# A change to a kernel

A Trainium2 kernel in raw Bass. Each change is traced through the code before it is run; then its result is given, and at the end why.

## The inputs

From the reference program:

~~~python
D_MODEL = 1024
BATCH = 1
SEQ = 256
DEPTH = 2
MEM_LEN = 256
EPS = 1e-6
GLA_HEADS = 4
GLA_DV = 96
GLA_DK = 48
GLA_QK = GLA_HEADS * GLA_DK
GLA_WIDTH = GLA_HEADS * GLA_DV
GLA_GATE_RANK = 16
GLA_TAU = 16.0
GLA_CHUNK = 64
CONV_WIDTH = 256
CONV_K = 3
MLA_HEADS = 6
MLA_NOPE = 64
MLA_ROPE = 32
MLA_V = 64
MLA_Q_RANK = 256
MLA_KV_RANK = 256
MLA_WIDTH = MLA_HEADS * MLA_V
ROPE_BASE = 10000.0
Q_BLOCK = 128
D_MIX = GLA_WIDTH + CONV_WIDTH + MLA_WIDTH
MEM_HEADS = 4
MEM_HEAD_DIM = 128
MEM_INNER = MEM_HEADS * MEM_HEAD_DIM
IN_SPLITS = (GLA_QK, GLA_QK, GLA_WIDTH, GLA_GATE_RANK, GLA_WIDTH,
             CONV_WIDTH, CONV_WIDTH, CONV_WIDTH, CONV_WIDTH,
             MLA_Q_RANK, MLA_KV_RANK, MLA_ROPE, MLA_WIDTH)
IN_WIDTH = sum(IN_SPLITS)
N_A_LAYERS = DEPTH // 2
N_B_LAYERS = DEPTH - N_A_LAYERS
D_FF = 2816
RMS_EPS = 1e-6
S5_GROUP_CH = 16
S5_GROUPS = D_MODEL // S5_GROUP_CH
S5_STATE = 64
DT_MIN = 0.001
DT_MAX = 0.1
N_HEADS = 16
HEAD_DIM = D_MODEL // N_HEADS
def setup_inputs(seed=0):
    out = dict(first_inputs(seed))
    for name, value in second_inputs(seed + 1).items():
        if name != "x":
            out[name + "_2"] = value
    return out
def setup_inputs(seed=0):
    import zlib
    import numpy as np
    out = dict(_drawn_inputs(seed))
    spreads = {}
    factors = {'gla_b_gate': 8.0,
     'gla_norm': 4.701,
     'mla_q_norm': 8.0,
     'mla_kv_norm': 8.0,
     'norm_xattn': 8.0,
     'norm_mem': 8.0,
     'ffn1_norm_2': 4.89,
     'mix_norm_2': 6.037,
     'ffn2_norm_2': 5.372,
     's5_a_re_2': 64.0,
     's5_a_im_2': 2.713,
     's5_log_dt_2': 2.806,
     's5_b_re_2': 3.773,
     's5_b_im_2': 3.841,
     's5_c_re_2': 3.835,
     's5_c_im_2': 3.807,
     'kv_norm_2': 8.0,
     'k_norm_cmp_2': 31.417,
     'k_norm_slc_2': 8.0,
     'k_norm_win_2': 8.0,
     'cmp_pos_k_2': 8.0,
     'q_norm_2': 8.0,
     'cmp_pos_v_2': 8.0}
    for name, (base, spread) in spreads.items():
        noise = np.random.default_rng([zlib.crc32(name.encode()), seed]).standard_normal(out[name].shape)
        drawn = base * np.exp(spread * noise) if base else spread * noise
        out[name] = __import__('jax').numpy.asarray(drawn.astype(out[name].dtype))
    for name, factor in factors.items():
        out[name] = (out[name] * factor).astype(out[name].dtype)
    return out
~~~

## The kernel

This version passes the check below. Parts that the changes do not touch are left out, as marked.

~~~python
import math
from contextlib import ExitStack
import numpy as np
import concourse.bass as bass
from concourse import mybir
F32 = mybir.dt.float32
F32R = mybir.dt.float32r
I32 = mybir.dt.int32
U8 = mybir.dt.uint8
ALU = mybir.AluOpType
ACT = mybir.ActivationFunctionType
AX = mybir.AxisListType
P = 128
SEQ, D, DEPTH = 256, 1024, 2
T = SEQ // P
# ... lines 16 to 37 left out
GROUPS, STATE, GCH = 64, 64, 16
NJ = GROUPS // 2
# ... lines 40 to 67 left out
        self.values, self.frees, self.banks = {}, {}, {}
# ... lines 69 to 72 left out
    def done(self, sem, *labels, frees=()):
        n = self.count[sem] = self.count.get(sem, 0) + 1
        for x in labels:
            assert x not in self.seen, x
            self.seen[x] = (sem, n)
        for bank in frees:
            self.new_frees.setdefault(bank, []).append((sem, n))
        return self.sems[sem], 1
    def when(self, label):
        if not self.final:
            return self.sems["weights_used"], 1
        sem, n = self.values[label]
        return self.sems[sem], n
# ... lines 86 to 88 left out
        self.values, self.frees, self.banks = self.seen, self.new_frees, self.new_banks
        self.final = True
def build(nc, book, d, out, bias_rows):
    ctx = ExitStack()
    done, when = book.done, book.when
    with ctx:
# ... lines 95 to 113 left out
        arena = sb("arena", [P, ARENA])
# ... lines 115 to 124 left out
        def area(name, *shape, at=None):
            n = int(np.prod(shape))
            o = top[0] if at is None else at
            top[0] = o + n
            assert top[0] <= ARENA, (name, top[0])
            v = arena[:, o:o + n]
            if len(shape) == 2:
                v = v.rearrange("p (a b) -> p a b", a=shape[0])
            elif len(shape) == 3:
                v = v.rearrange("p (a b c) -> p a b c", a=shape[0], b=shape[1])
            elif len(shape) == 4:
                v = v.rearrange("p (a b c e) -> p a b c e", a=shape[0], b=shape[1], c=shape[2])
            areas[name] = (o, n)
            return v
        sm_x = area("sm_x", 2, 2, 256)
        sm_p = area("sm_p", 2, 2, 256)
        sm_t = area("sm_t", 2, 4, P)
        junk = arena[:, 0:D]
        slots2 = [(sm_x[:, i], sm_p[:, i], sm_t[:, i]) for i in range(2)]
        common = top[0]
        mix = area("mix", T, D)
# ... lines 146 to 265 left out
        def lo_parts(dve, upto):
            for u in range(conv_next["dve"], min(upto, N_UNITS)):
                s = u % RING
                dve.wait_ge(hi_ready, u + 1)
                nc.vector.tensor_tensor(w_lo[:, s, 0:size(u)], w_raw[:, s, 0:size(u)],
                                        w_hi[:, s, 0:size(u)].bitcast(F32), ALU.subtract).then_inc(lo_ready, 1)
# ... lines 272 to 287 left out
        def bank(name):
            return psum[:, book.banks.get(name, 0), :]
# ... lines 290 to 329 left out
        def dve_lift(dve, tag, n, g, first=0):
            for f in range(n // 2):
                b = bank(f"{tag}.turn{f}")
                for c in range(2):
# ... lines 334 to 340 left out
                    if g is not None:
                        ins = nc.vector.scalar_tensor_tensor(lo, pb, g[:, k:k + 1], hi, ALU.mult, ALU.subtract)
                    else:
                        ins = nc.vector.tensor_tensor(lo, pb, hi, ALU.subtract)
# ... lines 345 to 355 left out
        def dve_mean(dve, tag, i, n, width, ready):
            dve.wait_ge(*when(ready))
            nc.vector.tensor_scalar(var[:, i:i + n], ssq[:, i:i + n], 1.0 / width, EPS, ALU.mult, ALU.add
# ... lines 359 to 362 left out
        def dve_rstd(dve, tag, i, n):
# ... lines 364 to 371 left out
            nc.vector.scalar_tensor_tensor(rstd[:, i:i + n], e, 1.5, y, ALU.add, ALU.mult
# ... lines 373 to 379 left out
        def dve_residual(dve, tag, names, ready=()):
            for c, name in enumerate(names):
                lo_parts(dve, chunk_end(name) + RING - 1)
                dve.wait_ge(used, chunk_end(name))
                for t in range(T):
                    hv = h[:, t, 512 * c:512 * c + 512]
                    nc.vector.tensor_tensor(hv, hv, bank(f"{name}.t{t}"), ALU.add
# ... lines 387 to 424 left out
        def dve_max(dve, tag, j, job):
# ... lines 426 to 429 left out
            if job["bias"] is not None:
                x = slot(j, job, 0)[:, :, 0:job["nk"]]
                nc.vector.scalar_tensor_tensor(x, b, job["scale"], job["bias"], ALU.mult, ALU.add
# ... lines 433 to 535 left out
        def sp_setup(sp):
            sp.dma_start(mix[:, :, :], d["mem"][0].rearrange("(t p) n -> p t n", p=P)).then_inc(loads["x"], 16)
# ... lines 538 to 646 left out
        def dve_rope_tables(dve):
# ... lines 648 to 657 left out
            step(nc.vector.tensor_scalar(k, ang, 1 / (2 * math.pi), MAGIC, ALU.mult, ALU.add), "rope_k0")
            step(nc.vector.tensor_scalar(k, k, MAGIC, None, ALU.subtract), "rope_k")
            step(nc.vector.scalar_tensor_tensor(r, k, -c1, ang, ALU.mult, ALU.add), "rope_r1")
            step(nc.vector.scalar_tensor_tensor(r, k, -c2, r, ALU.mult, ALU.add), "rope_r2")
            step(nc.vector.scalar_tensor_tensor(r, k, -c3, r, ALU.mult, ALU.add), "rope_r3")
# ... lines 663 to 665 left out
            step(nc.vector.scalar_tensor_tensor(r, rope_cs[:, 1], math.pi / 2, k, ALU.add, ALU.add), "rope_c0")
# ... lines 667 to 670 left out
        def pe_mem_kv(pe, l):
            pe.wait_ge(loads["x"], 16 * (l + 1))
            pe_lift(pe, f"memx{l}", nat(mix), KT, lambda f: ["ident"])
# ... lines 674 to 695 left out
        def act_mem_kv(act, l):
            act_lift(act, f"memx{l}", KT, gcol[f"norm_mem{l}"])
            if l == 0:
                hi_parts(act, RING)
                act.wait_ge(loads["x"], 16)
                act_squares(act, "mem", lambda t: mix[:, t, :], 0, D, [], [])
# ... lines 702 to 761 left out
        def dve_gla_b(dve, l):
# ... lines 763 to 765 left out
            nc.vector.tensor_tensor(gz, z, bc(bgate, 1, T), ALU.add
# ... lines 767 to 774 left out
        def dve_gla_c(dve, l):
            dve.wait_ge(*when(f"gla{l}.ln"))
            dve.wait_ge(*when(f"zero_q1{l}"))
            nc.vector.scalar_tensor_tensor(gz, gz, 0.0, gm, ALU.min, ALU.subtract
# ... lines 779 to 816 left out
        def dve_gla_d(dve, l):
            dve.wait_ge(*when(f"gla{l}.gbl"))
            dve.wait_ge(*when(f"gla{l}.enb"))
            nc.vector.tensor_tensor(gbl, gbl, bank(f"gla{l}.cumb"), ALU.subtract
# ... lines 821 to 872 left out
        def dve_gla_e(dve, l):
# ... lines 874 to 882 left out
            for n in range(3):
# ... lines 884 to 886 left out
                for a in range(2):
                    for g in range(2):
# ... lines 889 to 891 left out
                        else:
                            ins = nc.vector.scalar_tensor_tensor(gst[r, n, a], gst[r, n - 1, a], gdec[r, a, n:n + 1], u(n, a, g), ALU.mult, ALU.add)
# ... lines 894 to 916 left out
        def dve_gla_f(dve, l):
# ... lines 918 to 921 left out
            nc.vector.tensor_reduce(ssq[:, i:i + 8], gsq.rearrange("p t (a k) -> p (t a) k", a=GLA_H), AX.X, ALU.add
                                    ).then_inc(*done("gla_dve", f"gla{l}.ssq"))
            dve_mean(dve, f"gla{l}", i, 8, GLA_DV, f"gla{l}.ssq")
        def pool_gla_out(pool, l):
# ... lines 926 to 931 left out
            nc.gpsimd.tensor_tensor(g8, g8, bc(gnorm, 1, 8), ALU.mult).then_inc(*done("gla_pool", f"gla{l}.o_gain1"))
            pool.wait_ge(*when(f"gla{l}.o_gain1"))
            nc.gpsimd.tensor_tensor(mix[:, :, 0:GLA_W], go, both("ggate"), ALU.mult
                                    ).then_inc(*done("gla_pool", f"gla{l}.mix"))
# ... lines 936 to 958 left out
        def dve_conv_b(dve, l):
            dve.wait_ge(*when(f"conv{l}.moved"))
            dve.wait_ge(*when(f"conv{l}.gate"))
            nc.vector.tensor_tensor(cv[:, 2], cv[:, 2], bank(f"conv{l}.b").rearrange("p (t n) -> p t n", t=T), ALU.add
                                    ).then_inc(*done("conv_dve", f"conv{l}.sum", frees=(f"conv{l}.b",)))
            dve.wait_ge(*when(f"conv{l}.sum"))
            nc.vector.tensor_tensor(mix[:, :, GLA_W:GLA_W + CW], cv[:, 2], both("cb"), ALU.mult
                                    ).then_inc(*done("conv_dve", f"conv{l}.mix"))
# ... lines 967 to 1012 left out
        def dve_mla_up(dve, l):
# ... lines 1014 to 1017 left out
            def rotate(tag, x1, x2, shape, o1, o2, ready):
# ... lines 1019 to 1030 left out
                    nc.vector.tensor_tensor(r[i], x, y, ALU.mult).then_inc(*done("mla_dve", f"{tag}.r{i}"))
                dve.wait_ge(*when(f"{tag}.r3"))
                nc.vector.tensor_tensor(o1, f[0], f[1], ALU.subtract).then_inc(*done("mla_dve", f"{tag}.o0"))
                nc.vector.tensor_tensor(o2, f[2], f[3], ALU.add).then_inc(*done("mla_dve", f"{tag}.o1"))
# ... lines 1035 to 1060 left out
        def dve_mla_out(dve, l):
            a = GLA_W + CW
            for t in range(T):
                dve.wait_ge(*when(f"mla{l}.sm.pv{3 * t + 2}"))
                nc.vector.tensor_tensor(mix[:, t, a:a + MLA_W], bank(f"mla{l}.o{t}")[:, 0:MLA_W], cols("mgate", t), ALU.mult
                                        ).then_inc(*done("mla_dve", f"mla{l}.mix{t}", frees=(f"mla{l}.o{t}",)))
        def pe_mixer(pe, l):
# ... lines 1068 to 1089 left out
            pe_lift(pe, f"mixo{l}", nat(mix), KT,
                    lambda f: [[f"gla{l}.mix"], [f"conv{l}.mix"], [f"mla{l}.mix1"], []][f])
            for c in range(2):
                pe_chunk(pe, f"out{l}.{c}", lifted=None if c else f"mixo{l}")
        def act_mixer(act, l):
# ... lines 1095 to 1098 left out
            act_norm(act, f"mix{l}", 4 + 4 * l, [f"mem{l - 1}.h11"] if l else [], ["mem.sq1"] if l == 0 else [f"norm_x{l - 1}.sq1"])
            act.wait_ge(*when(f"mix{l}.rstd"))
# ... lines 1101 to 1120 left out
        def dve_mixer(dve, l):
            dve_lift(dve, f"mixx{l}", KT, gcol[f"norm_mix{l}"])
            lo_parts(dve, chunks[f"in{l}.0"][0] + RING)
            dve_norm(dve, f"mix{l}", 4 + 4 * l)
# ... lines 1125 to 1192 left out
        def dve_mem(dve, l):
# ... lines 1194 to 1200 left out
            for t in range(T):
                dve.wait_ge(*when(f"mem{l}.ohi{t}"))
                nc.vector.tensor_tensor(x_lo[:, 0:MEM_H, t * P:(t + 1) * P], bank(f"mem{l}.o{t}").rearrange("p (a k) -> p a k", a=MEM_H),
                                        x_hi[:, 0:MEM_H, t * P:(t + 1) * P].bitcast(F32), ALU.subtract
# ... lines 1205 to 1361 left out
            hi_parts(act, u0 + 9)
            silu(0)
            hi_parts(act, u0 + 10)
            if early:
                early()
            with act.Fori(1, NFC - 1) as c:
                body(c)
            v = u0 + 4 + 6 * (NFC - 2)
            conv_next["act"] = v + 6
            hi_parts(act, v + 8)
            hidden_hi(NFC - 1)
            hi_parts(act, v + 10)
            silu(NFC - 1)
            hi_parts(act, v + 12)
            hidden_hi(NFC)
            hi_parts(act, u0 + 66 + RING - 1)
        def dve_ffn(dve, f, first=None, early=None):
            u0 = ffn_first[f]
            i = RI_FFN[f]
            dve_lift(dve, f"ffx{f}", KT, gcol[("ffn1_norm", "ffn2_norm")[f % 2] + str(f // 2)])
            lo_parts(dve, u0 + RING)
            dve_norm(dve, f"ffn{f}", i)
            dve.wait_ge(*when(f"ffn{f}.rstd"))
            def hidden(c):
                dve.wait_ge(silu_done, c * 2 + (22 * f + 2))
                if not isinstance(c, int) or c:
                    dve.wait_ge(ftp_done, c + 11 * f)
                elif f:
                    dve.wait_ge(ftp_done, 11 * f)
                for t in range(T):
                    b = FF_FIRST[t] if isinstance(c, int) and c == 0 else t
                    nc.vector.scalar_tensor_tensor(f_hid[:, t, :], psum[:, b, FC:2 * FC], rstd[:, i + t:i + t + 1],
                                                   f_silu[:, t, :], ALU.mult, ALU.mult).then_inc(hid_done, 1)
            def hidden_lo(c):
                dve.wait_ge(fhi_done, c + 11 * f)
                nc.vector.tensor_tensor(f_lo[:, :, :], psum[:, 6, :].rearrange("p (a k) -> p a k", a=2),
                                        f_hi[:, :, :].bitcast(F32), ALU.subtract).then_inc(flo_done, 1)
            def lo_step(c, k):
                s = (u0 + 4 + k) % RING
                dve.wait_ge(hi_ready, c * 6 + (u0 + 5 + k))
                nc.vector.tensor_tensor(w_lo[:, s, :], w_raw[:, s, :], w_hi[:, s, :].bitcast(F32), ALU.subtract
                                        ).then_inc(lo_ready, 1)
            def body(c):
                lo_step(c, 0)
                lo_step(c, 1)
                hidden_lo(c)
                lo_step(c, 2)
                lo_step(c, 3)
                hidden(c)
                lo_step(c, 4)
                lo_step(c, 5)
            if first:
                first()
            lo_parts(dve, u0 + 9)
            hidden(0)
            lo_parts(dve, u0 + 10)
            if early:
                early()
            with dve.Fori(1, NFC - 1) as c:
                body(c)
            v = u0 + 4 + 6 * (NFC - 2)
            conv_next["dve"] = v + 6
            lo_parts(dve, v + 8)
            hidden_lo(NFC - 1)
            lo_parts(dve, v + 10)
            hidden(NFC - 1)
            lo_parts(dve, v + 12)
            hidden_lo(NFC)
            lo_parts(dve, u0 + 66 + RING - 1)
            dve.wait_ge(used, u0 + 66)
            for n in range(2):
                for t in range(T):
                    hv = h[:, t, 512 * n:512 * n + 512]
                    fr = [f"ff{f}.acc{FF_ACC[2 * t + n]}"]
                    if t == 1 and n == 1:
                        fr += [f"ff{f}.in0", f"ff{f}.in1", f"ff{f}.turn"]
                    nc.vector.scalar_tensor_tensor(hv, psum[:, FF_ACC[2 * t + n], :], 0.5, hv, ALU.mult, ALU.add
                                                   ).then_inc(*done("acc_dve", f"ff{f}.h{n}{t}", frees=fr))
        RI_FFN = [2, 22, 56, 58]
        FFN_AFTER = ["final", "s5", "ff1", "nsar"]
# ... lines 1442 to 1448 stand in the diff
        s5_par = area("s5_par", 16, P)
        s5_dt = area("s5_dt", 4)
        s5_sT = area("s5_sT", 4, NJ)
        rel_nat = area("rel_nat", NH)
        relT = area("relT", NBUCKET)
        assert areas["s5_par"][0] >= areas["proj"][0] and top[0] <= sum(areas["proj"])
        bias_r = area("bias_r", 512)
        odd = area("odd", 2)
        t_iota = area("t_iota", SEQ)
        c_re = area("c_re", KT, P)
        nc_re = area("nc_re", KT, P)
# ... lines 1460 to 1466 stand in the diff
        s5_prod = area("s5_prod", 4, NJ * GCH, at=areas["c_re"][0])
        pad = area("pad", 4, 1024, at=areas["uT"][0])
        zp = area("zp", 2, 4, SEQ, at=areas["s5_par"][0])
        sg = sm_p.rearrange("p a b c -> p a (b c)")
        def tables(q):
# ... lines 1472 to 1477 stand in the diff
            pool.dma_start(rel_nat[0:NBUCKET, :], d["rel_bias"]).then_inc(loads["s5"], 16)
        def pool_s5(pool):
            pool.wait_ge(*when("final.h11"))
            for i, nm in enumerate(("s5_b_re", "s5_b_im")):
                for g in range(2):
                    pool.dma_start(b_nat[64 * g:64 * g + 64, i], d[nm][0].rearrange("(j g) p h -> g p j h", g=2)[g]
                                   ).then_inc(loads["s5b"], 16)
            for i, nm in enumerate(("s5_c_re", "s5_c_im")):
                pool.dma_start(c_nat[:, i], d[nm][0].rearrange("g h p -> (g h) p").rearrange("(t r) p -> r t p", r=P)
                               ).then_inc(loads["s5b"], 16)
            def step(ins, label):
                ins.then_inc(*done("s5_pool", label))
                pool.wait_ge(*when(label))
            step(nc.gpsimd.iota(t_iota, pattern=[[1, SEQ]], base=0, channel_multiplier=0,
                                allow_small_or_imprecise_dtypes=True), "s5.iota")
            pool_fraction(pool, 0)
            pool_fraction(pool, 1)
            step(nc.gpsimd.memset(odd, 0.0), "s5.odd0")
            for i in range(4):
                step(nc.gpsimd.memset(odd[32 * i:32 * i + 32, 0:1], 1.0), f"s5.odd1{i}")
                step(nc.gpsimd.affine_select(out=odd[32 * i:32 * i + 32, 0:1], in_=odd[32 * i:32 * i + 32, 0:1],
                                             compare_op=ALU.is_gt, fill=0.0, base=GCH, pattern=[[0, 1]],
                                             channel_multiplier=-1), f"s5.odd2{i}")
            step(nc.gpsimd.tensor_scalar(odd[:, 1:2], odd[:, 0:1], -1.0, 1.0, ALU.mult, ALU.add), "s5.odd")
            step(nc.gpsimd.memset(pad, 0.0), "s5.pad0")
            pool.wait_ge(loads["s5b"], 96)
            for i in range(2):
                for g in range(2):
                    step(nc.gpsimd.tensor_scalar(pad[:, 2 + i].rearrange("p (t s) -> p t s", t=KT)[:, :, STATE * g:STATE * g + STATE],
                                                 c_nat[:, i], odd[:, g:g + 1], None, ALU.mult), f"s5.padc{i}{g}")
            pool.wait_ge(*when("s5.sT"))
            zr, zi = bc(s5_sT[:, 2], 2, GCH), bc(s5_sT[:, 3], 2, GCH)
            q = [s5_prod[:, i].rearrange("p (j h) -> p j h", j=NJ) for i in range(4)]
            for i, (x, y) in enumerate(((zr, 0), (zi, 1), (zr, 1), (zi, 0))):
                step(nc.gpsimd.tensor_tensor(q[i], b_nat[:, y], x, ALU.mult), f"s5.prod{i}")
            for i in range(2):
                for g in range(2):
                    r = slice(64 * g, 64 * g + 64)
                    o = pad[:, i].rearrange("p (j h) -> p j h", j=NJ)[r, :, GCH * g:GCH * g + GCH]
                    step(nc.gpsimd.tensor_tensor(o, q[2 * i][r], q[2 * i + 1][r], ALU.add if i else ALU.subtract), f"s5.padb{i}{g}")
            edges = bucket_edges()
            pool.wait_ge(*when("s5.relT"))
            step(nc.gpsimd.memset(bias_r[0:NH, :], NEG), "s5.bias_mask")
            for b in range(NBUCKET):
                if edges[b] is None:
                    continue
                hi = min(x for x in edges[b + 1:] if x is not None)
                n = hi - edges[b]
                step(nc.gpsimd.tensor_copy(bias_r[0:NH, SEQ - hi:SEQ - edges[b]],
                                           bc1(relT[0:NH, b:b + 1], n)),
                     f"s5.bias{b}")
            pool.dma_start(bias_rows, bc(bias_r[0:NH, 0:SKEW + 1], 1, P)).then_inc(loads["bias_out"], 16)
            for j in range(NJ):
                if j % 8 == 2 and j // 4 + 2 < NJ // 4:
                    pool_fraction(pool, j // 4 + 2)
                pool.wait_ge(*when(f"s5.z{j}.1"))
                pool.wait_ge(*when(f"s5.cos{j // 4}"))
                if j >= 2:
                    pool.wait_ge(*when(f"s5.y{j - 2}"))
                for i in range(2):
                    nc.gpsimd.tensor_tensor(zp[:, j % 2, 2 * i:2 * i + 2], zz[:, j % 2], s5_cs(j, i), ALU.mult
                                            ).then_inc(*done("s5_pool", f"s5.zp{j}.{i}"))
        def s5_cs(j, i):
            return bc(tables(j // 4)[:, 1 + i, (j % 4) * SEQ:(j % 4 + 1) * SEQ], 1, 2)
        def pool_fraction(pool, q):
            t = tables(q)
            pool.wait_ge(*when(f"s5.round{q}"))
            nc.gpsimd.tensor_tensor(t[:, 0], t[:, 0], t[:, 1], ALU.subtract).then_inc(*done("s5_pool", f"s5.frac{q}"))
        def act_turns(act, q):
            t = tables(q)
            if q >= 3:
                act.wait_ge(*when(f"s5.zp{4 * q - 9}.1"))
            elif q == 2:
                for x in ("s5.bb_im1", "s5.nc_im1"):
                    act.wait_ge(*when(x))
            else:
                act.wait_ge(*when("s5.iota"))
            for j in range(4):
                nc.scalar.activation(t[:, 0, j * SEQ:(j + 1) * SEQ], t_iota, ACT.Copy, scale=s5_sT[:, 1, 4 * q + j:4 * q + j + 1]
                                     ).then_inc(*done("s5_act", f"s5.turns{q}.{j}"))
        def act_tables(act, q):
# ... lines 1559 to 1563 left out
            nc.scalar.activation(t[:, 1], t[:, 1], ACT.Sin, scale=-TWO_PI, bias=half_pi).then_inc(*done("s5_act", f"s5.cos{q}"))
        def dve_round(dve, q):
            t = tables(q)
            dve.wait_ge(*when(f"s5.turns{q}.3"))
            nc.vector.tensor_scalar(t[:, 1], t[:, 0], MAGIC, MAGIC, ALU.add, ALU.subtract).then_inc(*done("s5_dve", f"s5.round{q}"))
        def dve_fraction(dve, q):
            t = tables(q)
            dve.wait_ge(*when(f"s5.round{q}"))
            nc.vector.tensor_tensor(t[:, 0], t[:, 0], t[:, 1], ALU.subtract).then_inc(*done("s5_dve", f"s5.frac{q}"))
        half_pi = s5_dt[:, 2:3]
        def act_s5_params(act):
            act.wait_ge(loads["s5"], 64)
            act.wait_ge(*when("s5.half_pi"))
            nc.scalar.activation(s5_dt[0:NJ, 0:2], s5_dt[0:NJ, 0:2], ACT.Exp).then_inc(*done("s5_act", "s5.dt"))
        def act_s5_params_2(act):
            act.wait_ge(*when("s5.tau"))
            nc.scalar.activation(s5_par[0:NJ, 4], s5_par[0:NJ, 2], ACT.Exp).then_inc(*done("s5_act", "s5.mag"))
            nc.scalar.activation(s5_par[0:NJ, 6], s5_par[0:NJ, 5], ACT.Sin, scale=TWO_PI).then_inc(*done("s5_act", "s5.s1"))
            nc.scalar.activation(s5_par[0:NJ, 7], s5_par[0:NJ, 5], ACT.Abs).then_inc(*done("s5_act", "s5.a1"))
            act.wait_ge(*when("s5.a1"))
            nc.scalar.activation(s5_par[0:NJ, 7], s5_par[0:NJ, 7], ACT.Sin, scale=-TWO_PI, bias=half_pi[0:NJ, :]).then_inc(*done("s5_act", "s5.c1"))
        def act_s5_params_3(act):
            act.wait_ge(*when("s5.turned"))
            nc.scalar.activation(s5_sT, bank("s5.parb")[:, 0:4 * NJ].rearrange("p (a k) -> p a k", a=4), ACT.Copy
# ... lines 1588 to 1590 left out
        def dve_s5_params(dve, part):
            def step(ins, label):
                ins.then_inc(*done("s5_dve", label))
                dve.wait_ge(*when(label))
            v = nc.vector
            r = [s5_par[0:NJ, i] for i in range(16)]
            a_re, a_im, are_dt, aim_dt, mag, tau, s1, c1 = r[:8]
            dt = bc(s5_dt[0:NJ, 0:2], 2, STATE)
            if part == 1:
# ... lines 1600 to 1605 left out
                step(v.tensor_scalar(r[8], aim_dt, MAGIC, MAGIC, ALU.add, ALU.subtract), "s5.tau1")
                step(v.tensor_tensor(tau, aim_dt, r[8], ALU.subtract), "s5.tau")
                step(v.tensor_tensor(r[8], a_re, a_re, ALU.mult), "s5.d0")
                step(v.tensor_tensor(r[9], a_im, a_im, ALU.mult), "s5.d1")
                step(v.tensor_tensor(r[8], r[8], r[9], ALU.add), "s5.d2")
                step(v.reciprocal(r[9], r[8]), "s5.d3")
            else:
# ... lines 1613 to 1615 left out
                step(v.tensor_scalar(c1, c1, 1.0, None, ALU.subtract), "s5.abm")
                step(v.tensor_tensor(r[10], c1, a_re, ALU.mult), "s5.z0")
                step(v.tensor_tensor(r[11], s1, a_im, ALU.mult), "s5.z1")
                step(v.tensor_tensor(r[10], r[10], r[11], ALU.add), "s5.z2")
# ... lines 1620 to 1622 left out
                step(v.tensor_tensor(r[10], r[10], r[11], ALU.subtract), "s5.z5")
                step(v.tensor_tensor(r[13], r[10], r[9], ALU.mult), "s5.z_im")
        def pe_s5_params(pe):
            pe.wait_ge(*when("s5.z_im"))
            b = take(pe, "T", "s5.parb")
            for i, r in enumerate((4, 5, 12, 13)):
                nc.tensor.transpose(psum[:, b, i * NJ:(i + 1) * NJ], s5_par[0:NJ, r], ident[0:NJ, 0:NJ])
# ... lines 1630 to 1632 left out
        def pe_s5(pe):
# ... lines 1634 to 1649 left out
            def drive(j):
# ... lines 1651 to 1653 left out
                b = take(pe, "S", f"s5.bu{j}")
                for i, w in enumerate((bb_re, bb_im)):
                    last = nc.tensor.matmul(psum[:, b, i * SEQ:(i + 1) * SEQ], w[r, k, :], uT[r, k, :], start=True, stop=True)
                last.then_inc(*done("s5_pe", f"s5.bu{j}"))
            drive(0)
            drive(1)
            for j in range(NJ):
                if j + 2 < NJ:
# ... lines 1662 to 1677 left out
        def pe_y_nat(pe, f):
            pe.wait_ge(*when(f"s5.gelu{2 * f + 1}"))
            b = take(pe, "T", f"s5.ynb{f}")
            for t in range(T):
                for c in range(2):
                    last = nc.tensor.transpose(psum[:, b, (2 * t + c) * P:(2 * t + c + 1) * P],
                                               uT[:, 2 * f + c, t * P:(t + 1) * P], ident[:])
            last.then_inc(*done("s5_pe", f"s5.ynt{f}"))
        def act_y(act, k):
            act.wait_ge(*when(f"s5.pre{k}"))
            nc.scalar.activation(uT[:, k, :], uT[:, k, :], ACT.Gelu_apprx_tanh).then_inc(*done("s5_act", f"s5.gelu{k}"))
            act.wait_ge(*when(f"s5.gelu{k}"))
            nc.scalar.activation(x_hi[:, k, :], uT[:, k, :], ACT.Copy).then_inc(*done("s5_act", f"s5.hi{k}"))
        def act_y_nat(act, f):
            act.wait_ge(*when(f"s5.ynt{f}"))
            nc.scalar.activation(y_nat[f], bank(f"s5.ynb{f}").rearrange("p (t n) -> p t n", t=T), ACT.Copy
                                 ).then_inc(*done("s5_act", f"s5.yn{f}", frees=(f"s5.ynb{f}",)))
        def act_s5(act):
            act_norm(act, "s5n", 60, ["ff0.h11"], ["ffn0.sq1"])
            for nm, i in PADS:
                for f in range(2):
                    act.wait_ge(*when(f"s5.{nm}t{f}"))
                    b = bank(f"s5.{nm}b{f}").rearrange("p (a k) -> p a k", a=4)
                    s = slice(4 * f, 4 * f + 4)
                    if nm == "c_re":
                        nc.scalar.activation(c_re[:, s], b, ACT.Copy).then_inc(*done("s5_act", f"s5.c_re{f}", frees=(f"s5.{nm}b{f}",)))
                    elif nm != "c_im":
                        nc.scalar.activation((bb_re, bb_im)[i][:, s], b, ACT.Copy
                                             ).then_inc(*done("s5_act", f"s5.{nm}{f}", frees=(f"s5.{nm}b{f}",)))
            for f in range(KT // 2):
                act.wait_ge(*when(f"s5.ut{f}"))
                for c in range(2):
                    k = 2 * f + c
                    nc.scalar.activation(uT[:, k, :], bank(f"s5.ub{f}")[:, c * SEQ:(c + 1) * SEQ], ACT.Copy,
                                         scale=gcol["mix_norm0"][:, k:k + 1]
                                         ).then_inc(*done("s5_act", f"s5.uT{k}", frees=((f"s5.ub{f}",) if c else ())))
            for q in range(NJ // 4):
                if q + 2 < NJ // 4:
                    act_turns(act, q + 2)
                if q >= 1:
                    act_y(act, q - 1)
                if q + 2 < NJ // 4:
                    act_tables(act, q + 2)
                if q >= 2 and q % 2 == 0:
                    act_y_nat(act, q // 2 - 1)
            act_y(act, NJ // 4 - 1)
            act_y_nat(act, KT // 2 - 1)
            for c in range(2):
                name = f"glu.{c}"
                hi_parts(act, chunk_end(name) + RING - 1)
                act.wait_ge(used, chunk_end(name))
                if c:
                    act.wait_ge(*when("s5.h01"))
                for t in range(T):
                    nc.scalar.activation(sg[:, t, :], bank(f"{name}.t{t}"), ACT.Sigmoid
                                         ).then_inc(*done("s5_act", f"s5.sg{c}{t}", frees=(f"{name}.t{t}",)))
        def dve_y(dve, k, lo):
            if k is not None:
                dve.wait_ge(*when(f"s5.y{4 * k + 3}"))
                nc.vector.scalar_tensor_tensor(uT[:, k, :], uT[:, k, :], gcol["d_skip"][:, k:k + 1], bank(f"s5.yb{k}")[:, 0:SEQ],
                                               ALU.mult, ALU.add).then_inc(*done("s5_dve", f"s5.pre{k}", frees=(f"s5.yb{k}",)))
            if lo is not None:
                dve.wait_ge(*when(f"s5.hi{lo}"))
                nc.vector.tensor_tensor(x_lo[:, lo, :], uT[:, lo, :], x_hi[:, lo, :].bitcast(F32), ALU.subtract
                                        ).then_inc(*done("s5_dve", f"s5.lo{lo}"))
        def dve_negated(dve):
            for nm, o in (("c_re", nc_re), ("c_im", nc_im)):
                for f in range(2):
                    dve.wait_ge(*when(f"s5.c_re{f}" if nm == "c_re" else f"s5.{nm}t{f}"))
                    src = bank(f"s5.{nm}b{f}").rearrange("p (a k) -> p a k", a=4)
                    nc.vector.tensor_scalar(o[:, 4 * f:4 * f + 4], src, -1.0, None, ALU.mult
                                            ).then_inc(*done("s5_dve", f"s5.n{nm}{f}", frees=(f"s5.{nm}b{f}",)))
        def dve_s5(dve):
            dve_norm(dve, "s5n", 60)
            dve.wait_ge(*when("s5n.rstd"))
            for f in range(KT // 2):
                if f == 2:
                    dve_negated(dve)
                if f >= 2:
                    dve.wait_ge(*when(f"s5.ut{f - 2}"))
# ... lines 1758 to 1786 stand in the diff
            dve_y(dve, KT - 1, KT - 3)
            dve_y(dve, None, KT - 2)
            dve_y(dve, None, KT - 1)
            dve.wait_ge(*when("s5.yn3"))
            for c in range(2):
                lo_parts(dve, chunk_end(f"glu.{c}") + RING - 1)
                for t in range(T):
                    dve.wait_ge(*when(f"s5.sg{c}{t}"))
                    x, hv = sg[:, t, :], h[:, t, 512 * c:512 * c + 512]
                    for i in range(2):
                        xi = x[:, 256 * i:256 * i + 256]
                        nc.vector.tensor_tensor(xi, xi, y_nat[2 * c + i][:, t], ALU.mult
                                                ).then_inc(*done("s5_dve", f"s5.gy{c}{t}" if i else f"s5.gy{c}{t}0"))
                    dve.wait_ge(*when(f"s5.gy{c}{t}"))
                    nc.vector.tensor_tensor(hv, hv, x, ALU.add).then_inc(*done("s5_dve", f"s5.h{c}{t}"))
        def bc1(col, n):
            return bass.AP(tensor=col.tensor, offset=col.offset, ap=[list(col.ap[0]), [0, n]])
        def sp_s5(sp):
            sp_units(sp, ffn_first[0] + 66, ffn_first[1])
        top[0] = common
        kTz = area("kTz", 8, 2, SEQ)
        vn = area("vn", T, 2, NKV * HD)
        kcTz = area("kcTz", 2, 64)
        vcz = area("vcz", NH, HD)
        w2 = area("w2", 2, HD)
        pos_nat = area("pos_nat", 2, P)
        posT = area("posT", 2, CMP_LEN // 2)
        posb = area("posb", 2)
        hid_k = area("hid_k", NKV, NCMP)
        hid_v = area("hid_v", NKV, QPK, 16)
        kc_nat = area("kc_nat", 2, HD)
        kc_sq = area("kc_sq", HD)
        head_mask = area("head_mask", 8)
        late = area("late", 1)
        gate = area("gate", T, NH, 3)
        xc = area("xc", T, NH, 16)
        pcT = area("pcT", T, 2, P)
        cm = area("cm", 4, NH)
        later = top[0]
        w1 = area("w1", 2, CMP_LEN // 2, CMP_HID)
        kn = area("kn", T, 2, NKV * 2 * HD)
        sn = area("sn", T, 2 * NKV, 2 * HD)
        src2 = area("src2", 2, NKV, SEQ)
        top[0] = later
        BT = area("BT", NH, SEQ)
        q_nat2 = area("q_nat2", T, D)
        qT = area("qT", KT, SEQ)
        more = area("more", 2, 3, 512)
        slots_nsa = slots2 + [(two_heads(more[:, i, 0]), two_heads(more[:, i, 1]), more[:, i, 2].rearrange("p (a k) -> p a k", a=4))
                              for i in range(2)]
        RI_KV, RI_K, RI_KC, RI_QN, RI_Q = 62, 64, 80, 82, 84
        kn16 = kn.rearrange("p t b (g x) -> p (t b g) x", g=NKV)
        ksq = sm_p.rearrange("p a b (c x) -> p (a b c) x", x=HD)
        def pool_kv(pool):
            def step(ins, label):
                ins.then_inc(*done("nsa_pool", label))
                pool.wait_ge(*when(label))
            pool.wait_ge(*when("s5.h11"))
            pool.wait_ge(loads["bias_out"], 16)
            for i, nm in enumerate("kv"):
                pool.dma_start(w1[:, i], d[f"cmp_{nm}_w1"].rearrange("(i l) d h -> (l d) i h", l=2)).then_inc(loads["nsa"], 16)
                pool.dma_start(w2[:, i], d[f"cmp_{nm}_w2"]).then_inc(loads["nsa"], 16)
                pool.dma_start(pos_nat[0:CMP_LEN // 2, i], d[f"cmp_pos_{nm}"].rearrange("(i l) d -> i (l d)", l=2)
                               ).then_inc(loads["nsa"], 16)
            step(nc.gpsimd.memset(kTz, 0.0), "nsa.kTz0")
            step(nc.gpsimd.memset(kcTz, 0.0), "nsa.kcTz0")
            step(nc.gpsimd.memset(hid_v, 0.0), "nsa.hid_v0")
            step(nc.gpsimd.memset(xc, 0.0), "nsa.xc0")
            step(nc.gpsimd.memset(ssq[:, RI_KC:RI_KC + 1], 0.0), "nsa.ssq0")
            step(nc.gpsimd.memset(late, 1.0), "nsa.late0")
            step(nc.gpsimd.affine_select(out=late, in_=late, compare_op=ALU.is_ge, fill=0.0, base=-(CMP_LEN - 1),
                                         pattern=[[0, 1]], channel_multiplier=1), "nsa.late")
            step(nc.gpsimd.memset(head_mask, 1.0), "nsa.hm0")
            step(nc.gpsimd.affine_select(out=head_mask, in_=head_mask, compare_op=ALU.is_ge, fill=0.0, base=0,
                                         pattern=[[-16, 8]], channel_multiplier=1), "nsa.hm1")
            step(nc.gpsimd.affine_select(out=head_mask, in_=head_mask, compare_op=ALU.is_ge, fill=0.0, base=15,
                                         pattern=[[16, 8]], channel_multiplier=-1), "nsa.hm")
            pool.wait_ge(*when("cmp.hid"))
            shifted = bass.AP(tensor=bias_rows.tensor, offset=bias_rows.offset + P - 1,
                              ap=[[SKEW, P], [P * (SKEW + 1), NH], [1, SEQ]])
# ... lines 1867 to 2008 left out
        def dve_kv_first(dve):
# ... lines 2010 to 2012 left out
            nc.vector.tensor_reduce(ssq[:, RI_K:RI_K + 16], ksq, AX.X, ALU.add).then_inc(*done("nsa_dve", "nsa.kss"))
# ... lines 2014 to 2129 left out
        def dve_nsa(dve):
# ... lines 2131 to 2134 left out
            sq = (sm_p.rearrange("p a b (c x) -> p (a b c) x", x=HD), sm_t.rearrange("p a b (c x) -> p (a b c) x", x=HD))
            q4 = q_nat2.rearrange("p t (a x) -> p t a x", x=HD)
            ss = ssq[:, RI_Q:RI_Q + 32].rearrange("p (t a) -> p t a", t=T)
            for c in range(2):
# ... lines 2139 to 2142 left out
                nc.vector.tensor_reduce(ss[:, :, 8 * c:8 * c + 8], sc, AX.X, ALU.add).then_inc(*done("nsa_dve", f"nsa.qss{c}"))
# ... lines 2144 to 2156 left out
            for t in range(T):
# ... lines 2158 to 2161 left out
                nc.vector.scalar_tensor_tensor(x, bank(f"cmp.scores{t}")[:, 0:256].rearrange("p (a c) -> p a c", a=NH)[:, :, 0:n],
                                               HD ** -0.5, BT[:, :, first:first + CMP_STRIDE * (n - 1) + 1:CMP_STRIDE],
                                               ALU.mult, ALU.add).then_inc(*done("cmp_dve", f"cmp.x{t}", frees=(f"cmp.scores{t}",)))
# ... lines 2165 to 2167 left out
                nc.vector.tensor_tensor(x, x, bc(cm[:, 2 * t], 2, n), ALU.subtract).then_inc(*done("cmp_dve", f"cmp.sub{t}"))
            def compressed_scaled():
                for t in range(T):
# ... lines 2171 to 2176 left out
                    step(nc.vector.tensor_reduce(m, x, AX.X, ALU.add), f"cmp.sum{t}")
# ... lines 2178 to 2184 left out
            for t in range(T):
                for x in range(2):
                    dve.wait_ge(*when(f"nsa.hi{t}{x}"))
                    nc.vector.tensor_tensor(x_lo[:, 4 * x:4 * x + 4, t * P:(t + 1) * P],
                                            bank(f"nsa.o{t}{x}").rearrange("p (a k) -> p a k", a=4),
                                            x_hi[:, 4 * x:4 * x + 4, t * P:(t + 1) * P].bitcast(F32), ALU.subtract
# ... lines 2191 to 2193 left out
        only = book.upto
# ... lines 2195 to 2206 left out
        def _(sp):
# ... lines 2208 to 2214 left out
            sp.dma_start(mix[:, :, :], d["mem"][0].rearrange("(t p) n -> p t n", p=P)).then_inc(loads["x"], 16)
# ... lines 2216 to 2330 left out
~~~

## The check

Each version is built for the chip and then run in the instruction-level simulator with its race detector on. The run must end, and the outputs must be finite and agree with the reference within bounds. A version can fail by a data race, a semaphore race, a deadlock, NaN or inf, wrong values, a read of memory that it has not written, or a refusal by the build. The simulator fills memory that was never written with NaN and refuses most reads of bytes that still belong to an earlier tile. The race detector takes semaphore waits and drains, with what follows from them, as order. Queue order serves between TensorE's matmuls and transposes, except in the row-tile case below; on another engine it does not order a compute instruction's write after an earlier compute instruction's read, whatever the distance. It also counts as data races, when nothing orders them, two engines on one PSUM bank and 32-partition quadrant, reads included; two matmuls from different row tiles of one tiling mode into one bank and quadrant; and two Pool instructions in which different Q7 cores both read or both write the same 16 partitions, the cores being counted from each operand's start partition. A wait on an engine's compute instruction covers its earlier compute instructions. Most reads of SBUF or PSUM bytes last written under another tensor's name are refused, padding included.

## Change 1, to the kernel above

~~~diff
--- before.py
+++ after.py
@@ -1442,7 +1442,7 @@
         FFN_JUNK = ["final.sq1", "s5n.sq1", "kvn.sq1", "qn.sq1"]
         TWO_PI = 2 * math.pi
         top[0] = common
-        mc = area("mc", 2, 2, SEQ)
+        mc = area("mc", 2, 2, 2, SEQ)
         zz = area("zz", 2, 2, SEQ)
         bb_re = area("bb_re", KT, P)
         bb_im = area("bb_im", KT, P)
@@ -1460,7 +1460,7 @@
         nc_im = area("nc_im", KT, P)
         uT = area("uT", KT, SEQ)
         tab = area("tab", 3, 3, 4 * SEQ)
-        y_rest = area("y_rest", 2, T, 2 * P)
+        y_rest = sm_t.rearrange("p a (t b) k -> p a t (b k)", t=T)
         y_nat = (f_silu[:, :, :], f_hid[:, :, :], y_rest[:, 0], y_rest[:, 1])
         b_nat = area("b_nat", 2, NJ, GCH, at=areas["mc"][0])
         c_nat = area("c_nat", 2, KT, STATE)
@@ -1472,6 +1472,7 @@
             return tab[:, (q + 1) % 3]
         def pool_s5_loads(pool):
             pool.wait_ge(*when("mla1.mix1"))
+            pool.wait_ge(*when("gla1.mix"))
             for i, nm in enumerate(("s5_a_re", "s5_a_im")):
                 pool.dma_start(s5_par[0:NJ, i, :], d[nm][0].rearrange("(j g) p -> j (g p)", g=2)).then_inc(loads["s5"], 16)
             pool.dma_start(s5_dt[0:NJ, 0:2], d["s5_log_dt"][0].rearrange("(j g) -> j g", g=2)).then_inc(loads["s5"], 16)
@@ -1758,29 +1759,35 @@
                 for t in range(T):
                     nc.vector.tensor_scalar((f_silu, f_hid)[f % 2][:, t, :], h[:, t, 2 * f * P:(2 * f + 2) * P],
                                             rstd[:, 60 + t:61 + t], None, ALU.mult).then_inc(*done("s5_dve", f"s5.un{f}.{t}"))
+            def turned_back(j):
+                dve.wait_ge(*when(f"s5.bu{j}"))
+                if j % 4 == 0:
+                    dve.wait_ge(*when(f"s5.cos{j // 4}"))
+                if j >= 2:
+                    dve.wait_ge(*when(f"s5.z{j - 2}.1"))
+                m = mc[:, j % 2]
+                bu = bank(f"s5.bu{j}").rearrange("p (a k) -> p a k", a=2)
+                nc.vector.tensor_tensor(m[:, 0], bu, s5_cs(j, 0), ALU.mult).then_inc(*done("s5_dve", f"s5.mc{j}"))
+                nc.vector.tensor_tensor(m[:, 1], bu, s5_cs(j, 1), ALU.mult
+                                        ).then_inc(*done("s5_dve", f"s5.ms{j}", frees=(f"s5.bu{j}",)))
+            turned_back(0)
             for j in range(NJ):
-                q, s = j // 4, j % 2
+                q = j // 4
                 if j % 4 == 2 and q + 2 < NJ // 4:
                     dve_round(dve, q + 2)
-                    if q % 2:
-                        dve_fraction(dve, q + 2)
-                dve.wait_ge(*when(f"s5.bu{j}"))
-                if j % 4 == 0:
-                    dve.wait_ge(*when(f"s5.cos{q}"))
-                if j >= 1:
-                    dve.wait_ge(*when(f"s5.z{j - 1}.1"))
+                if j + 1 < NJ:
+                    turned_back(j + 1)
+                if j % 4 == 2 and q % 2 and q + 2 < NJ // 4:
+                    dve_fraction(dve, q + 2)
+                m = mc[:, j % 2]
+                dve.wait_ge(*when(f"s5.ms{j}"))
+                nc.vector.tensor_tensor(m[:, 0, 0], m[:, 0, 0], m[:, 1, 1], ALU.add).then_inc(*done("s5_dve", f"s5.w{j}.0"))
+                nc.vector.tensor_tensor(m[:, 0, 1], m[:, 0, 1], m[:, 1, 0], ALU.subtract).then_inc(*done("s5_dve", f"s5.w{j}.1"))
                 if j >= 2:
                     dve.wait_ge(*when(f"s5.zp{j - 2}.1"))
-                bu = bank(f"s5.bu{j}").rearrange("p (a k) -> p a k", a=2)
-                nc.vector.tensor_tensor(mc[:, 0], bu, s5_cs(j, 0), ALU.mult).then_inc(*done("s5_dve", f"s5.mc{j}"))
-                nc.vector.tensor_tensor(mc[:, 1], bu, s5_cs(j, 1), ALU.mult
-                                        ).then_inc(*done("s5_dve", f"s5.ms{j}", frees=(f"s5.bu{j}",)))
-                dve.wait_ge(*when(f"s5.ms{j}"))
-                nc.vector.tensor_tensor(mc[:, 0, 0], mc[:, 0, 0], mc[:, 1, 1], ALU.add).then_inc(*done("s5_dve", f"s5.w{j}.0"))
-                nc.vector.tensor_tensor(mc[:, 0, 1], mc[:, 0, 1], mc[:, 1, 0], ALU.subtract).then_inc(*done("s5_dve", f"s5.w{j}.1"))
                 for i in range(2):
                     dve.wait_ge(*when(f"s5.w{j}.{i}"))
-                    nc.vector.tensor_tensor_scan(zz[:, s, i], bc1(s5_sT[:, 0, j:j + 1], SEQ), mc[:, 0, i], 0.0, ALU.mult, ALU.add
+                    nc.vector.tensor_tensor_scan(zz[:, j % 2, i], bc1(s5_sT[:, 0, j:j + 1], SEQ), m[:, 0, i], 0.0, ALU.mult, ALU.add
                                                  ).then_inc(*done("s5_dve", f"s5.z{j}.{i}"))
                 if j % 4 == 2 and j >= 6:
                     dve_y(dve, q - 1, q - 3 if q >= 3 else None)
~~~

### Trace

1. The hunks, in order.
   - `mc` grows from (2, 2, SEQ) to (2, 2, 2, SEQ): 1024 to 2048 words.
   - `y_rest` stops being an area and becomes a view of `sm_t`.
   - `pool_s5_loads` gains a wait on `gla1.mix`.
   - The DVE loop in `dve_s5` moves the two multiplies into `turned_back(j)`, issued one trip ahead into `mc[:, j % 2]`. `dve_fraction` moves behind it, the `zp{j - 2}.1` wait moves to just before the scan, and the `z{j - 1}.1` wait becomes `z{j - 2}.1`.

2. Layout, in words from `common`.
   - Before: mc 0, zz 1024, bb_re 2048, bb_im 3072, s5_par 4096.
   - After: mc 0..2047, zz 2048, bb_re 3072, bb_im 4096, s5_par 5120..7167, then s5_dt 4, s5_sT 128, rel_nat 16, relT NBUCKET.
   - Everything up to `tab` moves up 1024 words. `y_rest` took 2·2·256 = 1024 at the end, so the peak after `tab` is what it was. The growth is cancelled.

3. Does `area(..., at=...)` move anything by surprise? It sets `top[0] = o + n`. `b_nat` takes 2·32·16 = 1024 at mc, so `c_nat` (2·8·64 = 1024) begins at 1024. Both keep their absolute places, but `c_nat` now lies in `mc[:, 1]` instead of `zz`. `s5_prod` (2048) covers c_re and nc_re, `pad` (4096) covers uT and the first 2048 words of `tab`, and `zp` (2·4·256 = 2048) exactly covers `s5_par` (16·128). These relative overlaps are unchanged.

4. The assert asks `s5_par` to start at or after `proj`, and the end to be within `proj`. The start only rises. The end is near 7348 if NBUCKET is 32. The length of `proj` is in left-out lines. IN_WIDTH is 3120, so two sequence tiles of projections make 6240 words. `mix` takes the first 2048, and a full `proj` behind it would end at 8288 or later. Nothing printed contradicts the assert, though its exact margin cannot be formed.

5. What do the early DMAs into the moved `s5_par` overwrite? `mla1.mix1` is the last DVE read of `mgate`. Pool's last read of `proj` is `both("ggate")` in `gla1.mix`, and issuing a DMA behind it on the Pool queue does not show that this read is finished. The new `pool.wait_ge(*when("gla1.mix"))` closes exactly that. Could the wait meet its own future? It would if `pool_gla_out(1)` came later on Pool. The call order is left out, and no printed line places it later; the `mixo1` lift needs the same label. `half_pi` sits in s5_dt, and its writer is left out.

6. `y_rest` view: `sm_t` is [P, 2, 4, 128]; with t=2, b=2 the pair (b k) has strides 128 and 1, so it merges to 256. `y_rest[:, 0]` is [P, 2, 256], the shape `act_y_nat` writes. Writers are ACT `s5.yn2` and `s5.yn3`; readers are DVE `gy1*`, after `dve.wait_ge(*when("s5.yn3"))`. `junk` is sm_x and `sg` is sm_p, so neither collides. The MLA and memory softmax users of `sm_t` precede the FFN. The next printed user is `sq` in `dve_nsa`, whose squares come from the query phase after the DVE residual. The bytes belong to tensor `arena` either way.

7. Shapes in `turned_back`: `m = mc[:, j % 2]` is [P, 2, 2, 256], `m[:, 0]` is [P, 2, 256], and both `bu` and `s5_cs(j, 0)` are [P, 2, 256]. There is one PSUM input, which is legal for VectorE. The scan reads `m[:, 0, i]`, [P, 256]. `area` has a branch for four dims.

8. First trips. `turned_back(0)` waits bu0 and cos0 and writes mc[0]. At j=0, `turned_back(1)` waits bu1 and writes mc[1].
   - Is `c_nat` still being read? Pool does `padc` before `prod` and `padb`, each stepped with a wait. The `bb_re`/`bb_im` copies feeding bu come from transposes of `pad`. The printed data chain therefore puts bu0 after all of them; the exact drive waits are left out.
   - Then wait ms0, w0.0, w0.1, and scans into zz[0].
   - j=1: `turned_back(2)` waits z0.1, the last reader of mc[0], before overwriting it. ms1, w1, scans into zz[1].

9. Middle trip j=6.
   - `dve_round(3)` waits turns3.3, which needs zp3.1, long possible.
   - `turned_back(7)` waits bu7 and z5.1, and writes mc[1].
   - `dve_fraction(3)` follows, then ms6.
   - w6.0 writes m00 from m00 and m11; w6.1 writes m01 from m01 and m10. They are disjoint.
   - `zp4.1` is awaited before zz[0] is written. The removed early position guarded only zz, since Pool never reads mc.
   - The same-engine reads all have waits: ms6 for w, w6.i for the scan. The Trainium skill says the VectorE DRAIN does not make a same-engine read-after-write safe, so these waits matter.

10. Tables. `turned_back(8)` runs at j=7 and waits cos2 because 8 % 4 is 0. ACT makes cos2 at q=0 after Pool's frac2 in Pool trip 2. Generally cosQ, for Q at least 3, needs pre{Q-3} from DVE trip 4Q-6 and the round at trip 4Q-6, both before trip 4Q-1, where it is now awaited. For reuse, turns3 waits zp3.1, which follows z3 and hence ms3. Reading ahead makes table reads earlier, never later.

11. Can lookahead deadlock with PE? DVE trip j needs bu{j+1}, which PE issues in its trip j-1, after y{j-2} at most. That needs zp{j-2}, from z{j-2}, which DVE finished two trips earlier. Bank reuse for bu comes from ms, which is now earlier.
    - A tighter cycle would exist for the y banks: y4 waiting on pre0 (trip 6) while trip 6 waits for bu7, issued after y4. It would need a single y bank. The allocation is left out. Printed lines schedule `dve_y` three steps after the group ends, and nothing printed shows one bank.
    - `pe_y_nat` placement is also unseen.

12. Last trips. j=30 issues `turned_back(31)`. j=31 skips by `j + 1 < NJ`, waits ms31 and zp29.1, and scans. Every label ms0..ms31 is made once, so the `x not in self.seen` assert holds. Waits are by label, so reordered counts on `s5_dve` follow the book.

13. Weighing. No printed line leaves a race. The riskiest new access is the write of `mc[:, (j+1) % 2]` while the trip before may still be scanning that half, closed by `dve.wait_ge(*when(f"s5.z{j - 2}.1"))` in `turned_back`. What remains is in unseen lines: the y bank count, the size of `proj`, and the Pool call order. The forecast is a pass.

Verdict before the run: it passes the check (chance of passing: 80 in 100).

### Result

The version passed the check.

## Why change 1 passed

A near version failed with a data race:

~~~text
RaceCondition: Single-core race (core 0)
WRITE(arena) without proper synchronization with prior op READ(arena) which is Pool instruction #72, but this WRITE is only synchronized with Pool instructions through #71. The current op is SDMA packets on SWDGE queue 0 (qPoolDynamic) engines 0,1,2,3,4,5,6,7,8,9,10,11,12,13,14,15 (#0 on engine 0).
Prior Instruction I-1310 :  PL TensorTensor wait:S[gla_pool]>=5 out=[dt.float32@arena_set+3072:[[25792, 128], [1024, 2], [1, 384]]] in=[dt.float32@arena_set+19204:[[25792, 128], [1, 768]], dt.float32@arena_set+7952:[[25792, 128], [3120, 2], [1, 384]]] op=AluOpType.mult  update:S[gla_pool]++1
[cut]
~~~

From that version to this one:

~~~diff
--- before.py
+++ after.py
@@ -1473,4 +1473,5 @@
         def pool_s5_loads(pool):
             pool.wait_ge(*when("mla1.mix1"))
+            pool.wait_ge(*when("gla1.mix"))
             for i, nm in enumerate(("s5_a_re", "s5_a_im")):
                 pool.dma_start(s5_par[0:NJ, i, :], d[nm][0].rearrange("(j g) p -> j (g p)", g=2)).then_inc(loads["s5"], 16)
~~~

The easiest place to break is the DMA into moved `s5_par`. Doubling `mc` to `mc = area("mc", 2, 2, 2, SEQ)` adds 1024 words ahead of it. `common` is 3 · 1024 = 3072, the message's offset for the `mix` output. `s5_par` therefore starts at 3072 + 5120 = 8192, and was at 7168 before.

The message's Pool instruction reads its second input at 7952, step 3120, 384 wide. That matches `both("ggate")` in `gla1.mix` and covers 7952 to 8335 and 11072 to 11455. The two `s5_par` loads now write words 8192 to 8447 on partitions 0 to 31, so they hit `ggate`. At the old place they wrote 7168 to 7423 and missed it. That placement, not a wait, protected the earlier kernel.

The near version's loads waited only on `mla1.mix1`, and the message finds the write synchronized with Pool only through #71; the read is #72. Pool's own wait on `gla1.o_gain1`, which stands just before the read, already covers the multiply ahead of it. Being issued behind it on the Pool queue did not order the DMA's write after that read: this rule comes from the check and the message. The message prints no destination, so the exact DMA is likely one of the two `s5_par` loads. The added `pool.wait_ge(*when("gla1.mix"))` waits for the read itself, and the run passed.

The trace in hindsight. Step 5 decided it: it named the Pool read of `both("ggate")`, said that issue order does not finish it, and closed it with the added wait. The near run confirms this pair. 

The result settles for the simulator the doubts left open: the assert on `proj` (steps 4 and 13), the Pool call order (step 5), the drive waits (step 8), and the y banks and `pe_y_nat` placement (step 11). All of these rested on left-out lines. The message adds what step 4 lacked: its 7952 less the 784 words of earlier splits puts `proj` at 7168, if it is packed in that order. A chip run is not run.

To carry over. When a buffer grows and shifts the areas behind it in a shared arena, recompute which old bytes each early DMA now covers. Where the last reader there is a compute instruction, require a completion wait or an explicit drain that covers it, even when that reader is an earlier instruction of the engine that issues the DMA.
